# A change to a kernel

A Trainium2 kernel in Tile for eight cores. Each change is traced through the code before it is run; then its result is given, and at the end why.

## The inputs

From the reference program:

~~~python
D_MODEL = 1024
BATCH = 1
SEQ = 1024
DEPTH = 2
HEAD_DIM = 64
SWA_HEADS = 8
SWA_KV_HEADS = 2
SWA_WINDOW = 128
SWA_BLOCK = SWA_WINDOW
RWKV_HEADS = 8
RWKV_DIM = RWKV_HEADS * HEAD_DIM
RWKV_W_LORA = 64
RWKV_A_LORA = 64
RWKV_G_LORA = 128
RWKV_GN_EPS = 64e-5
NSA_HEADS = 16
NSA_KV_HEADS = 4
CMP_LEN = 32
CMP_STRIDE = 16
CMP_HIDDEN = 256
SEL_LEN = 64
N_SEL = 8
NSA_WINDOW = 256
NSA_QBLOCK = 64
N_BRANCH = 3
D_FF = 2816
CONV_WIDTH = 3
NORM_EPS = 1e-6
N_EVEN = (DEPTH + 1) // 2
N_ODD = DEPTH // 2
SWA_Q_COLS = SWA_HEADS * HEAD_DIM
SWA_KV_COLS = SWA_KV_HEADS * HEAD_DIM
SWA_COLS = SWA_Q_COLS + 2 * SWA_KV_COLS
RWKV_SPLITS = (RWKV_DIM, RWKV_DIM, RWKV_DIM, RWKV_W_LORA, RWKV_A_LORA, RWKV_G_LORA)
RWKV_COLS = sum(RWKV_SPLITS)
HY_COLS = SWA_COLS + RWKV_COLS
HY_OUT = SWA_Q_COLS + RWKV_DIM
NSA_KV_COLS = NSA_KV_HEADS * HEAD_DIM
NSA_SPLITS = (NSA_HEADS * HEAD_DIM,) + (NSA_KV_COLS,) * 6 + (NSA_HEADS * N_BRANCH,)
NSA_COLS = sum(NSA_SPLITS)
~~~

The reference program's inputs, by name, type and shape, before any split over the cores:

~~~text
x: bfloat16 [1, 1024, 1024]
mix_pre_g: bfloat16 [2, 1024]
mix_post_g: bfloat16 [2, 1024]
ffn_pre_g: bfloat16 [2, 1024]
ffn_post_g: bfloat16 [2, 1024]
hy_w_in: bfloat16 [1, 1024, 2560]
hy_w_out: bfloat16 [1, 1024, 1024]
swa_sinks: bfloat16 [1, 8]
rwkv_mu: bfloat16 [1, 1792]
rwkv_w0: bfloat16 [1, 512]
rwkv_w2: bfloat16 [1, 64, 512]
rwkv_a0: bfloat16 [1, 512]
rwkv_a2: bfloat16 [1, 64, 512]
rwkv_g2: bfloat16 [1, 128, 512]
rwkv_k_k: bfloat16 [1, 512]
rwkv_k_a: bfloat16 [1, 512]
rwkv_r_k: bfloat16 [1, 8, 64]
rwkv_ln_g: bfloat16 [1, 512]
rwkv_ln_b: bfloat16 [1, 512]
nsa_w_in: bfloat16 [1, 1024, 2608]
nsa_w_out: bfloat16 [1, 1024, 1024]
nsa_cmp_pos_k: bfloat16 [1, 32, 64]
nsa_cmp_w1_k: bfloat16 [1, 32, 64, 256]
nsa_cmp_w2_k: bfloat16 [1, 256, 64]
nsa_cmp_pos_v: bfloat16 [1, 32, 64]
nsa_cmp_w1_v: bfloat16 [1, 32, 64, 256]
nsa_cmp_w2_v: bfloat16 [1, 256, 64]
ffn_w_up: bfloat16 [2, 1024, 5632]
ffn_conv_w: bfloat16 [2, 3, 2816]
ffn_conv_b: bfloat16 [2, 2816]
ffn_w_down: bfloat16 [2, 2816, 1024]
~~~

## The kernel

This version passes the check below. Parts that the changes do not touch are left out, as marked.

~~~python
import contextlib
import numpy as np
import ml_dtypes
from concourse import mybir
import concourse.bass as bass
from concourse.kernels.custom_comms import mesh
from concourse.replica_groups import PhysicalAddress, get_dma_mask_from_physical, logical_to_physical_core_id
BF = mybir.dt.bfloat16
F32 = mybir.dt.float32
I32 = mybir.dt.int32
ACT = mybir.ActivationFunctionType
ALU = mybir.AluOpType
AX = mybir.AxisListType.X
GROUPS = [list(range(8))]
ds = bass.ds
NEG = -1e30
SELV = 3e38
def input_shard_spec():
    return {"x": (None, ("core_a", "core_b", "hbm"), None)}
def _bf(a):
    return np.asarray(a, np.float32).astype(ml_dtypes.bfloat16)
def _tables():
# ... lines 23 to 41 left out
    t["mlow"] = _bf(np.tile((same & (s > u)).astype(np.float32), (1, 4)))
# ... lines 43 to 77 left out
    for g in range(4):
        for r in range(4):
            sl = np.float32(2.0 ** (-8.0 * (4 * g + r + 1) / 16))
            s1 = np.float32(_bf(sl))
            s2 = np.float32(_bf(sl - s1))
            s3 = np.float32(_bf(sl - s1 - s2))
            for a, v in enumerate((s1, s2, s3)):
                qc[g, a + 1, :, r] = v
                qc[g, a + 4, :, r] = v
# ... lines 87 to 120 left out
def kernel(tc, ins, outs):
    nc = tc.nc
    V, S, G, PE, SY = nc.vector, nc.scalar, nc.gpsimd, nc.tensor, nc.sync
# ... lines 124 to 127 left out
    with tc.sbuf_pool(name="st", bufs=1) as st, tc.sbuf_pool(name="w1", bufs=1) as wp, \
# ... lines 129 to 131 left out
        def PM():
            return [pb.tile([128, 512], F32, tag="b", name="psm") for _ in range(2)]
        def PB(shape, dt=F32):
            phase["n"] += 1
            nb = phase["nb"]
            pool = phase["b"] if phase["n"] % (nb + 2) < nb else pb
            return pool.tile(shape, dt, tag="b", name="psb")
        def PD(shape, dt=F32):
            return phase["d"].tile(shape, dt, tag="d", name="psd")
        @contextlib.contextmanager
        def psum(nb, nd):
            with contextlib.ExitStack() as es:
                phase.update(n=0, nb=nb, b=es.enter_context(tc.psum_pool(name="pq", bufs=nb)) if nb else None,
                             d=es.enter_context(tc.psum_pool(name="pd", bufs=nd)) if nd else None)
                yield
        def load_const(n, dt, pre=None, parts=None):
            a = tabs[n]
            src = a[:, :] if pre is None else a[ds(pre, 1)].rearrange("o p f -> p (o f)")
            t = st.tile([src.shape[0], src.shape[1]], dt, name="c_" + n)
            SY.dma_start(out=t[:], in_=src)
            return t
        def mm(out, l, r, a=True, z=True):
            return PE.matmul(out, l, r, start=a, stop=z)
        x = st.tile([128, 1024], F32, name="xres")
        xb = tp.tile([128, 1024], BF, name="xb", tag="b2k", bufs=4)
        SY.dma_start(out=xb[:], in_=ins["x"][0])
        def row_bc(ap, n, name, pool=tp, tag=None):
            t = pool.tile([128, n], BF, name=name, tag=tag or name)
            SY.dma_start(out=t[:], in_=ap.to_broadcast([128, n]) if False else ap.partition_broadcast(128))
            return t
        def grow(nm, l):
            return row_bc(ins[nm][l], 1024, "grow", wp, tag="gpre" if "pre" in nm else "gpost")
        g_mix_pre = grow("mix_pre_g", 0)
        pz = wp.tile([128, 512], BF, name="pz", tag="gpost")
        V.memset(pz[:], 0.0)
        with tc.psum_pool(name="pwu", bufs=1) as pwu:
            pw0 = pwu.tile([128, 512], F32, name="pw0")
# ... lines 169 to 171 left out
        w_in = wp.tile([128, 8, 652], BF, tag="w_up", name="w_in")
        hw = ins["hy_w_in"][0].rearrange("(n p) c -> p n c", p=128)
        g4 = pid // 4
        def win(o, src, n=64):
            return SY.dma_start(out=w_in[:, :, o:o + n], in_=hw[:, :, ds(src, n)])
# ... lines 177 to 182 left out
        w2a = st.tile([128, 64], BF, name="w2a")
# ... lines 184 to 186 left out
        NCOL = 12
        cb16 = st.tile([128, NCOL], BF, name="cb16")
        G.memset(cb16[:], 0.0)
        cols = st.tile([128, NCOL], F32, name="cols")
        omu = st.tile([128, 4], F32, name="omu")
        half = st.tile([128, 2], F32, name="half")
        oka = st.tile([128, 1], F32, name="oka")
        nka = st.tile([128, 1], F32, name="nka")
        b2r = st.tile([128, 2], BF, name="b2r")
        geps = st.tile([128, 1], F32, name="geps")
# ... lines 197 to 199 left out
        def load_cols(dep):
            def put(out, src):
                order(S.dma_start(out=out, in_=src), dep)
            one_ = lambda a: a.rearrange("(p o) -> p o", o=1)
            mu = ins["rwkv_mu"][0]
            m2 = mu[0:1024].rearrange("(h c) -> h c", h=2)
            put(cb16[:, 2:4], mu[1536:1792].rearrange("(c p) -> p c", c=2))
            put(cb16[:, 0:1], m2[:, ds(pac * 64, 64)].unsqueeze(2))
            for c, n in ((4, "rwkv_w0"), (5, "rwkv_a0"), (6, "rwkv_k_k"), (7, "rwkv_k_a")):
                put(cb16[:, c:c + 1], ins[n][0][ds(pac * 64, 64)].unsqueeze(0).to_broadcast([2, 64]).unsqueeze(2))
            put(cb16[64:128, 1:2], one_(mu[ds(1024 + pac * 64, 64)]))
            put(cb16[:, 8:9], ins["rwkv_r_k"][0][ds(pac, 1)].to_broadcast([2, 64]).unsqueeze(2))
            put(cb16[:, 9:10], ins["swa_sinks"][0][ds(pac, 1)].partition_broadcast(128))
# ... lines 213 to 218 left out
        def sync_after(inst, dep):
            tc.add_manual_dep(inst.ins, dep.ins.name,
                              mybir.DependencyInfo(mybir.DependencyClass.Sync, mybir.DependencyReason.DATA),
                              reason="bulk load order")
        def load_wout(src, split, deps=None):
            t = wp.tile([128, 8, 1024], BF, tag="w_out", name="w_out")
            if split:
                for e in range(2):
                    SY.dma_start(out=t[64 * e:64 * e + 64, :, :],
                                 in_=src[512 * e:512 * e + 512, :].rearrange("(n p) c -> p n c", p=64))
            else:
                d = SY.dma_start(out=t[:], in_=src.rearrange("(n p) c -> p n c", p=128))
                if deps is not None:
                    deps.append(d)
            return t
        def load_dn(l, i, deps=None):
            dn = ins["ffn_w_down"][l].rearrange("(r q) c -> q r c", r=8)
            n = 128 if i < 2 else 96
            t = wp.tile([128, 8, 1024], BF, tag="w_out" if i == 2 else "w_dn%d" % i, name="w_dn%d" % i)
            d = SY.dma_start(out=t[0:n], in_=dn[128 * i:128 * i + n])
            if deps is not None:
                deps.append(d)
            return t
        def load_ffn(l, deps=None):
# ... lines 243 to 245 left out
            wu = wp.tile([128, 8, 704], BF, tag="w_up", name="w_up")
            SY.dma_start(out=wu[:, :, 0:352], in_=up[:, :, ds(pid * 352, 352)])
            SY.dma_start(out=wu[:, :, 352:704], in_=up[:, :, ds(2816 + pid * 352, 352)])
            cv16 = wp.tile([128, 3, 4], BF, tag="cv16", name="cv16")
            cv = wp.tile([128, 3, 4], F32, tag="cv", name="cv")
# ... lines 251 to 263 left out
        eps = st.tile([128, 1], F32, name="eps")
        V.memset(eps[:], 1e-6)
        one = st.tile([128, 1], F32, name="one")
        V.memset(one[:], 1.0)
        loaded = [S.preload_act_table_set("natural_log_exp_and_others")]
        def rsqrt(v, n):
            ti = tp.tile([128, 8], I32, name="rs_i")
            y = tp.tile([128, 3, 8], F32, name="rs_y")
            a = tp.tile([128, 2, 8], F32, name="rs_a")
# ... lines 273 to 281 left out
        def halves(ss, src, ns=(0, 1), after=None):
            for n in ns:
                junk = tp.tile([128, 512], BF, name="junk")
                i = S.activation(junk[:], src(n), ACT.Square, accum_out=ss[:, n:n + 1])
                if after is not None:
                    order(i, after)
        def H(t, n):
            return t[:, 512 * n:512 * n + 512]
        def order(inst, dep):
            tc.add_manual_dep(inst.ins, dep.ins.name,
                              mybir.DependencyInfo(mybir.DependencyClass.NoSync, mybir.DependencyReason.DATA),
                              reason="table order")
        def table(name, dep):
            d = S.preload_act_table_set(name)
            order(d, dep)
            loaded[0] = d
        def act(out, src, func, **kw):
            i = S.activation(out, src, func, **kw)
            if loaded[0] is not None:
                order(i, loaded[0])
            return i
        def inv_rms(src, bias, scale=1.0 / 1024):
            l = tp.tile([128, 1], F32, name="q_l")
            r = tp.tile([128, 1], F32, name="q_r")
            act(l[:], src, ACT.Ln, scale=scale, bias=bias)
            return r, act(r[:], l[:], ACT.Exp, scale=-0.5)
        def prep(g, src=None, after=None):
            src = x if src is None else src
            ss = tp.tile([128, 2], F32, name="ssA")
            halves(ss, lambda n: H(src, n), after=after)
            A = tp.tile([128, 1], F32, name="sA")
            V.tensor_tensor(out=A[:], in0=ss[:, 0:1], in1=ss[:, 1:2], op=ALU.add)
            xg = tp.tile([128, 1024], BF, name="xg", tag="xg", bufs=1)
            for n in range(2):
                (V if src is not x else G).tensor_tensor(out=H(xg, n), in0=H(src, n), in1=H(g, n), op=ALU.mult)
            return A, xg
        evac, vevac = [], []
        def spread(srcs, nwarm, pw=None):
            mine = tp.tile([128, 8, 128], BF, name="mine", bufs=1)
            with tc.psum_pool(name="pt", bufs=4) as ptp, contextlib.ExitStack() as es:
                for c in range(4):
                    pt = ptp.tile([128, 2, 128], F32, name="pt")
# ... lines 324 to 331 left out
                if pw is None:
                    pw = es.enter_context(tc.psum_pool(name="pw", bufs=1)).tile([128, 512], F32, name="pw")
                for _ in range(nwarm):
                    mm(pw[:, 0:256], ident[:], mine[:, 0:2, :])
            hT = [wp.tile([128, 8, 2, 128], BF, tag="hT%d" % c, name="hT%d" % c) for c in range(4)]
# ... lines 337 to 343 left out
        def diag(r, r2=None):
            dg = tp.tile([128, 128], BF, name="dg")
            if r2 is None:
                V.tensor_scalar(out=dg[:], in0=ident[:], scalar1=r[:], scalar2=None, op0=ALU.mult)
            else:
                lastdg[0] = V.tensor_scalar(out=dg[:], in0=ident[:], scalar1=r[:], scalar2=r2[:], op0=ALU.mult, op1=ALU.mult)
            return dg
        def gather_first(pre):
            A, xg = pre
            r, ri = inv_rms(A[:], eps[:])
            table("exp_and_others", ri)
            return spread([(xg, diag(r))], 26), ri, evac[-1]
        lastmm = [None]
        HALVES = ((0, 512), (512, 1024))
        PIECES = ((0, 512), (512, 768), (768, 1024))
        def out_proj(pm, lhs, w):
            for a, b in PIECES:
                for kk in range(8):
                    lastmm[0] = mm(pm[a // 512][:, a % 512:a % 512 + b - a], lhs(kk), w[:, kk, a:b], kk == 0, kk == 7)
        def cross(pm, g_post, pre, g_next, func, PIECES=PIECES, nwarm=12):
            mg = tp.tile([128, 1024], F32, name="mg", tag="f4k")
            np_ = len(PIECES)
            ss = tp.tile([128, np_], F32, name="ss")
            h = tp.tile([128, 2], F32, name="q_h")
            with contextlib.ExitStack() as es:
                if g_next is not None:
                    A, xg = pre
                    mgg = tp.tile([128, 1024], BF, name="mgg", tag="b2k", bufs=4)
                    sb = tp.tile([128, np_], F32, name="sb")
                    sc = tp.tile([128, np_], F32, name="sc")
                    Ab = tp.tile([128, 1], F32, name="q_A")
                    V.tensor_scalar(out=Ab[:], in0=A[:], scalar1=1.0 / 1024, scalar2=1e-6, op0=ALU.mult, op1=ALU.add)
                    pw = es.enter_context(tc.psum_pool(name="pw", bufs=1)).tile([128, 512], F32, name="pw")
# ... lines 377 to 379 left out
                for j, (a, b) in enumerate(PIECES):
                    src = pm[a // 512][:, a % 512:a % 512 + b - a]
                    junk = tp.tile([128, 512], BF, name="junk")
                    S.activation(junk[:, 0:b - a], src, ACT.Square, accum_out=ss[:, j:j + 1])
                    V.tensor_tensor(out=mg[:, a:b], in0=src, in1=g_post[:, a:b], op=ALU.mult)
                    if j == 0 and np_ == 2:
                        V.tensor_scalar(out=h[:, 1:2], in0=ss[:, 0:1], scalar1=1.0 / 1024, scalar2=1e-6,
                                        op0=ALU.mult, op1=ALU.add)
                    if j == 1 and np_ == 3:
                        V.tensor_tensor(out=h[:, 0:1], in0=ss[:, 0:1], in1=ss[:, 1:2], op=ALU.add)
                        V.tensor_scalar(out=h[:, 1:2], in0=h[:, 0:1], scalar1=1.0 / 1024, scalar2=1e-6,
# ... lines 391 to 395 left out
                    junk = tp.tile([128, 512], BF, name="junk")
                    S.activation(junk[:, 0:b - a], mg[:, a:b], ACT.Square, accum_out=sc[:, j:j + 1])
                    jk = tp.tile([128, 512], BF, name="junkv")
# ... lines 399 to 403 left out
                t = tp.tile([128, 6], F32, name="q_t")
# ... lines 405 to 415 left out
                d2 = tp.tile([128, 128], BF, name="dg")
# ... lines 417 to 425 left out
        def fl(t):
            return t[:].rearrange("p a b -> p (a b)")
        def proj(ps, w, c0, m, hT, part=None):
            for c in (range(4) if part is None else (part,)):
                for hf in range(2):
                    for k in range(2):
                        mm(ps[0:m, hf, :], w[:, 2 * c + k, c0:c0 + m], hT[c][:, 4 * hf:4 * hf + 4, k, :],
                           c + k == 0, c == 3 and k == 1)
        def proj2(w, hT, c0, c1, m=128):
            ps = [PD([128, 2, 512]), PD([128, 2, 512])]
            for part in range(4):
                for p_, c in zip(ps, (c0, c1)):
                    proj(p_, w, c, m, hT, part)
            return ps
        def layer0(hT):
            stage = contextlib.ExitStack()
            with tc.sbuf_pool(name="l0", bufs=1) as L, tc.sbuf_pool(name="l0t", bufs=2) as lt, stage:
                stage.enter_context(psum(0, 3))
                TAGS = dict(thw="u1", Apa="u1", tha="u2", Apb="u2", ld="u3", ATa="u3", Lc="u4", ATb="u4",
                            lo="u5", Xa="u5", vT="u6", Xb="u6")
                def T(shape, name, dt=BF):
                    return L.tile(shape, dt, name=name, tag=TAGS.get(name, name))
                def project(c0):
                    p_ = PD([128, 2, 512])
                    proj(p_, w_in, c0, 128, hT)
                    return p_
                def shifted(p_, ci, name):
                    ta = tp.tile([128, 1024], F32, name="ta", tag="f4k")
                    tb = tp.tile([128, 1024], F32, name="tb", tag="f4k")
                    S.activation(ta[:], fl(p_), ACT.Copy, scale=omu[:, ci:ci + 1])
                    S.activation(tb[:], fl(p_), ACT.Copy, scale=cols[:, ci:ci + 1])
                    o = T([128, 1024], name)
                    G.tensor_tensor(out=o[:, 1:1024], in0=ta[:, 1:1024], in1=tb[:, 0:1023], op=ALU.add)
                    G.tensor_copy(o[:, 0:1], ta[:, 0:1])
                    return o
                ps, ps_lo = proj2(w_in, hT, 0, 384)
                t1 = tp.tile([128, 1024], F32, name="t1", tag="f4k")
# ... lines 463 to 467 left out
                t1 = tp.tile([128, 1024], F32, name="t1", tag="f4k")
# ... lines 469 to 518 left out
                EP = T([128, 8, 65], "EP")
                G.memset(EP[:, :, 0:1], 1.0)
                S.activation(EP[:, :, 1:65], v8(Lc), ACT.Exp)
                EN = T([128, 512], "EN")
                S.activation(EN[:], Lc[:], ACT.Exp, scale=-1.0)
                EC = T([128, 8], "EC", F32)
# ... lines 525 to 528 left out
                AR = T([128, 4, 2, 128], "AR")
# ... lines 530 to 568 left out
                X = [T([128, 8, 128], "Xa"), T([128, 8, 128], "Xb")]
# ... lines 570 to 572 left out
                def chunk(h, lhs, j, dst, m, eng):
                    hr = slice(64 * h, 64 * h + 64)
                    p_ = PB([128, 4, 128])
                    for q in range(4):
                        mm(p_[:, q, :], lhs[hr, 128 * q:128 * q + 128], AR[hr, q, j, :])
                    o = dst[:, 4 * h:4 * h + 4, :]
                    if eng is V:
                        V.tensor_tensor(out=o, in0=p_[:], in1=m, op=ALU.mult)
                    else:
                        S.activation(o, p_[:], ACT.Copy)
                        G.tensor_tensor(out=o, in0=o, in1=m, op=ALU.mult)
# ... lines 584 to 616 left out
                def side_gate():
                    gl = gl_sh
                    ti_ = S.activation(gl[:], gl[:], ACT.Tanh, scale=0.5)
                    table("natural_log_exp_and_others", ti_)
                    G.tensor_scalar(out=gl[:], in0=gl[:], scalar1=0.5, scalar2=0.5, op0=ALU.mult, op1=ALU.add)
                    sg["g"] = gl
                gt = T([128, 8, 64], "gt")
                bon = T([128, 2, 4], "bon", F32)
                def side_bonus():
                    pg = PB([128, 8, 64])
                    for i in range(8):
                        mm(pg[:, i, :], sg["g"][:, 128 * i:128 * i + 128], g2[:])
                    S.activation(gt[:], pg[:], ACT.Copy)
                    rkk = T([128, 512], "rkk")
                    G.tensor_tensor(out=rkk[:], in0=kp[:], in1=r[:], op=ALU.mult)
                    pbo = PB([128, 4, 2])
                    for q in range(4):
                        mm(pbo[:, q, :], rkk[:, 128 * q:128 * q + 128], b2r[:])
                    V.tensor_copy(bon[:].rearrange("p h q -> p q h"), pbo[:])
# ... lines 636 to 638 left out
                def side_diag():
                    G.tensor_tensor(out=dE[:], in0=ident[0:64, 0:64].unsqueeze(1).to_broadcast([64, 16, 64]),
                                    in1=ECj[:].rearrange("p a b -> p (a b)").unsqueeze(2).to_broadcast([64, 16, 64]),
                                    op=ALU.mult)
                def side_affine():
                    lb = lambda t: t[:].unsqueeze(1).to_broadcast([128, 8, 64])
                    G.tensor_tensor(out=G1[:], in0=gt[:], in1=lb(lng), op=ALU.mult)
                    G.tensor_tensor(out=G2[:], in0=Vt[:, :, 64:128],
                                    in1=bon[:].rearrange("p a b -> p (a b)").unsqueeze(2).to_broadcast([128, 8, 64]),
                                    op=ALU.mult)
                    G.tensor_tensor(out=G2[:], in0=G2[:], in1=lb(lnb), op=ALU.add)
                    G.tensor_tensor(out=G2[:], in0=G2[:], in1=gt[:], op=ALU.mult)
                def side_incl(lhs, dst):
                    for h in range(2):
                        chunk(h, lhs, 1, dst, mask(m1, 1), S)
# ... lines 654 to 683 left out
                X = X[xi]
# ... lines 685 to 688 left out
                RT = T([64, 8, 128], "RT")
                O = T([128, 8, 128], "O")
# ... lines 691 to 693 left out
                def trans(dst, er, e, flip, eng=V):
                    p_ = PB([64, 8, 64])
                    for ti in range(8):
                        l, r_ = X[er, ti, 0:64], Btok[er, ti, :]
                        mm(p_[:, ti, :], *((r_, l) if flip else (l, r_)))
                    V.tensor_tensor(out=dst[:], in0=p_[:], in1=dE[:, e:16:2, :], op=ALU.add)
                def inflow(dst, er):
                    p_ = PB([64, 8, 64])
                    for ti in range(8):
                        mm(p_[:, ti, :], Btok[er, ti, :], X[er, ti, 64:128], True, False)
                        mm(p_[:, ti, :], Ktok[er, ti, :], Vc[er, ti, :], False, True)
                    S.activation(dst[:], p_[:], ACT.Copy)
                def pair():
                    pc = PB([64, 8, 64])
                    for ti in range(7):
                        mm(pc[:, ti, :], P1[:, ti, :], P2T[:, ti, :])
                    V.tensor_copy(Pc[:, 0:7], pc[:, 0:7])
                    pn = PB([64, 8, 64])
                    for ti in range(7):
                        mm(pn[:, ti, :], i64, N2[:, ti, :], True, False)
                        mm(pn[:, ti, :], P2T[:, ti, :], N1[:, ti, :], False, True)
                    S.activation(Nc[:, 0:7], pn[:, 0:7], ACT.Copy)
                    G.tensor_copy(Se[:, 1, :], Nc[:, 0, :])
                def step(j):
                    pc = PB([64, 64])
                    mm(pc[:], i64, Nc[:, j, :], True, False)
                    mm(pc[:], Pc[:, j, :], Se[:, j, :], False, True)
                    V.tensor_copy(Se[:, j + 1, :], pc[:])
                def odd(h):
                    po = PB([64, 4, 64])
                    for q in range(4):
                        ti = 4 * h + q
                        mm(po[:, q, :], i64, N1[:, ti, :], True, False)
                        mm(po[:, q, :], P1T[:, ti, :], Se[:, ti, :], False, True)
                    S.activation(So[:, 4 * h:4 * h + 4], po[:], ACT.Copy)
                def fill_rt(h):
                    pr = PB([64, 4, 128])
                    for q in range(4):
                        ti = 4 * h + q
                        mm(pr[:, q, :], X[:, ti, 0:64], AMr[:, ti, :], True, False)
                        mm(pr[:, q, :], ident[:, 64 * h:64 * h + 64], AR[:, q, 1, :], False, True)
                    S.activation(RT[:, 4 * h:4 * h + 4, :], pr[:], ACT.Copy)
# ... lines 736 to 740 left out
                def fill_s(a):
                    sw["s%d" % a] = pS = PD([128, 4, 256])
                    for b in range(4):
                        i = 4 * a + b
                        mm(pS[:, b, :], qT[:, 128 * i:128 * i + 128], kT[:, 128 * i:128 * i + 256], True, False)
                        bo = 256 if i == 0 else 0
                        mm(pS[:, b, :], ident[:], swab[:, bo:bo + 256], False, True)
                def fill_m(p):
                    pS = sw["s%d" % (p // 2)]
                    i, b = 2 * p, 2 * (p % 2)
                    n2 = negm[:, i:i + 2]
                    V.reduce_max(n2, pS[:, b:b + 2, :], axis=AX)
                    V.tensor_scalar(out=n2, in0=n2, scalar1=sink, scalar2=-1.0, op0=ALU.max, op1=ALU.mult)
                    for j in range(2):
                        act(Pm[:, i + j, :], pS[:, b + j, :], ACT.Exp, bias=negm[:, i + j:i + j + 1],
                            accum_out=sm[:, i + j:i + j + 1])
                def fill_sum():
                    es = T([128, 8], "es", F32)
                    act(es[:], negm[:], ACT.Exp, bias=sink)
                    V.tensor_tensor(out=sm[:], in0=sm[:], in1=es[:], op=ALU.add)
                    V.reciprocal(rec[:], sm[:])
                def fill_pt(a):
                    pT = PD([128, 8, 128], BF)
                    for b in range(4):
                        for e in range(2):
                            PE.transpose(pT[:, 2 * b + e, :], Pm[:, 4 * a + b, 128 * e:128 * e + 128], ident[:])
                    PT = lt.tile([128, 8, 128], BF, name="swaPT")
                    S.activation(PT[:], pT[:], ACT.Copy)
                    sw[a] = PT
                def fill_o(a):
                    pO = PD([128, 4, 64])
                    for b in range(4):
                        i = 4 * a + b
                        if i > 0:
                            mm(pO[:, b, :], sw[a][:, 2 * b, :], Vt[:, i - 1, 0:64], True, False)
                        mm(pO[:, b, :], sw[a][:, 2 * b + 1, :], Vt[:, i, 0:64], i == 0, True)
                    V.tensor_tensor(out=O[:, 4 * a:4 * a + 4, 0:64], in0=pO[:],
                                    in1=rec[:, 4 * a:4 * a + 4].unsqueeze(2).to_broadcast([128, 4, 64]), op=ALU.mult)
                def out_half(h):
# ... lines 780 to 787 left out
                    ysq = lt.tile([128, 4, 64], F32, name="ysq")
                    S.activation(ysq[:], py[:], ACT.Square)
                    var = lt.tile([128, 4], F32, name="var")
# ... lines 791 to 793 left out
                    yc = lt.tile([128, 4, 64], F32, name="yc")
# ... lines 795 to 797 left out
                os_ = tp.tile([128, 8, 128], BF, name="os_", tag="b2k", bufs=4)
                def send_half(h):
                    pt = PB([128, 4, 128], BF)
                    for i in range(4):
                        PE.transpose(pt[:, i, :], O[:, 4 * h + i, :], ident[:])
                    if h == 0:
                        S.activation(os_[:, 0:4], pt[:], ACT.Copy)
                    else:
                        V.tensor_copy(os_[:, 4:8], pt[:])
# ... lines 807 to 840 left out
                orc = tp.tile([128, 8, 128], BF, name="orc", tag="b2k", bufs=4)
# ... lines 842 to 845 left out
        def ffn_layer(f, hT):
            wu, cv, wd = f["wu"], f["cv"], f["wd"]
            recs = []
            for i in range(3):
# ... lines 850 to 855 left out
                c1 = tp.tile([128, 1024], F32, name="c1", tag="f4k")
# ... lines 857 to 863 left out
                ge = tp.tile([128, 1024], BF, name="ge", tag="b2k", bufs=4)
# ... lines 865 to 868 left out
                ac = tp.tile([128, 8, 128], BF, name="ac", tag="b2k", bufs=4)
                V.tensor_tensor(out=ac[0:m].rearrange("p a b -> p (a b)"), in0=fl(pv)[0:m], in1=ge[0:m], op=ALU.mult)
                rc = tp.tile([128, 8, 128], BF, name="rc", tag="rc%d" % i, bufs=1)
# ... lines 872 to 875 left out
            def dn(i, kk, a, b):
                m = 128 if i < 2 else 96
                return mm(pm[a // 512][:, a % 512:a % 512 + b - a], recs[i][0:m, kk, :], wd[i][0:m, kk, a:b],
                          i == 0 and kk == 0, i == 2 and kk == 7)
            for i in range(2):
                for kk in range(8):
                    for n in range(2):
                        last = dn(i, kk, 512 * n, 512 * n + 512)
                    if i == 1 and kk == 4:
                        mid = last
            for a, b in HALVES:
# ... lines 887 to 897 left out
        g2 = st.tile([128, 64], BF, name="g2")
# ... lines 899 to 916 left out
        nw = wp.tile([128, 8, 652], BF, tag="w_up", name="w_in")
# ... lines 918 to 924 left out
        with tc.sbuf_pool(name="l1", bufs=1) as L, tc.sbuf_pool(name="l1t", bufs=2) as np1:
            def T(shape, name, dt=BF):
                return L.tile(shape, dt, name=name)
            def LC(n, dt, pre=None, rows=None, dst=None):
                a = tabs[n]
                src = a[:, :] if pre is None else a[ds(pre, 1)].rearrange("o p f -> p (o f)")
                if dst is None:
                    t = T([src.shape[0], src.shape[1]], "c_" + n, dt)
                    dst = t[:]
                else:
                    t = None
                late(SY.dma_start(out=dst, in_=src))
                return t
            def late(d):
                sync_after(d, early)
            parS = pid % 2
            Q = T([128, 4, 4, 128], "Q")
            ksT = T([128, 1024], "ksT")
            kwT = T([128, 1280], "kwT")
            kcT = T([128, 64], "kcT")
            LC("qcon", BF, gq, dst=Q[64:128].rearrange("p a b c -> p (a b c)"))
            LC("kcon", BF, dst=ksT[64:128, :])
            LC("kwcon", BF, dst=kwT[64:128, :])
            LC("kccon", BF, dst=kcT[64:128, :])
            tri = LC("tri", BF, parS)
            triT = LC("triT", BF, parS)
            cm = LC("cm", BF, parS)
            fo = LC("fo", F32, parS)
            cbk = LC("cb", F32, parS)
            wm = LC("wm", BF)
            wmT = LC("wmT", BF)
            V.memset(kwT[0:64, 0:256], 0.0)
            V.memset(kcT[0:64, :], 0.0)
            zer = T([1, 320], "zer")
            V.memset(zer[:], 0.0)
            w1s, w2s, poss = [], [], []
            for nm in ("k", "v"):
                w1 = T([128, 16, 256], "cw1" + nm)
                late(SY.dma_start(out=w1[:], in_=ins["nsa_cmp_w1_" + nm][0].rearrange("(m l) d f -> (l d) m f", l=2)))
                w2 = T([128, 2, 64], "cw2" + nm)
                late(SY.dma_start(out=w2[:], in_=ins["nsa_cmp_w2_" + nm][0].rearrange("(a p) d -> p a d", p=128)))
                po = T([128, 16], "cpo" + nm)
                pa = ins["nsa_cmp_pos_" + nm][0].rearrange("(m l) d -> l d m", l=2)
                for l in range(2):
                    late(SY.dma_start(out=po[64 * l:64 * l + 64, :], in_=pa[l]))
                w1s.append(w1)
                w2s.append(w2)
                poss.append(po)
            pbias = T([128, 4], "pbias", F32)
            with tc.psum_pool(name="pbi", bufs=1) as pbi:
                pp_ = pbi.tile([128, 4], F32, name="pp")
                for a in range(2):
                    for fh in range(2):
                        for m in range(16):
                            last = mm(pp_[:, 2 * a + fh:2 * a + fh + 1], w1s[a][:, m, 128 * fh:128 * fh + 128],
                                      poss[a][:, m:m + 1], m == 0, m == 15)
                            order(last, lastmm[0])
                lastmm[0] = last
                hT = cross(pm, g_post, pre, g_next, "gelu_apprx_tanh_and_others", HALVES, 6)
                order(V.tensor_copy(pbias[:], pp_[:]), vevac[-1])
            hTd = [t[:].rearrange("p (i w) k t -> p w i k t", w=2) for t in hT]
            with psum(2, 2):
                ps, ps2 = proj2(nw, hT, 256, 384)
                kc2 = [T([128, 1024], "kc2"), T([128, 1024], "vc2")]
                for a in range(2):
                    sr = fl(ps)[64 * a:64 * a + 64, :]
                    first = V.tensor_copy(kc2[a][0:64, :], sr)
                    S.activation(kc2[a][64:128, 0:1023], sr[:, 1:1024], ACT.Copy)
                g_mix_post = grow("mix_post_g", 1)
                with_dep = []
                g_next = grow("ffn_pre_g", 1)
                pre = prep(g_next)
                w_out = load_wout(ins["nsa_w_out"][0], False, with_dep)
                ffn = load_ffn(1, with_dep)
                for d in with_dep:
                    sync_after(d, first)
                V.tensor_copy(ksT[0:64, :], fl(ps2)[0:64, :])
                S.activation(kwT[0:64, 256:1280], fl(ps2)[64:128, :], ACT.Copy)
                for m in range(2):
                    pq = PB([128, 512])
                    for k in range(8):
                        mm(pq[:], nw[:, k, 128 * m:128 * m + 128], hTd[k // 2][:, ds(par, 1), :, k % 2, :], k == 0, k == 7)
                    for e in range(2):
                        dst = Q[0:64, :, 2 * m + e, :]
                        src = pq[64 * e:64 * e + 64, :].rearrange("p (i t) -> p i t", i=4)
                        if e == 0:
                            V.tensor_scalar(out=dst, in0=src, scalar1=0.125, scalar2=None, op0=ALU.mult)
                        else:
                            S.activation(dst, src, ACT.Copy, scale=0.125)
                wide = lambda t: t.rearrange("p (a b) -> p a b", b=128)[:, 0:3:2, :]
                def win_steps():
                    for i in range(4):
                        mx = np1.tile([128, 4], F32, name="wmx")
                        for r in range(4):
                            pS = PB([128, 384])
                            mm(pS[:], Q[:, i, r, :], kwT[:, ds(par * 128 + 256 * i, 384)], True, False)
                            mm(wide(pS[:]), ident[:], wide(wm[:]), False, True)
                            V.reduce_max(mx[:, r:r + 1], pS[:], axis=AX)
                            yield
                        nw_ = np1.tile([128, 4], BF, name="nwm")
                        V.tensor_scalar(out=nw_[:], in0=mx[:], scalar1=-1.0, scalar2=None, op0=ALU.mult)
                        ps_ = PB([1, 4, 128])
                        for r in range(4):
                            mm(ps_[:, r, :], nw_[:, r:r + 1], ident[:])
                        S.activation(Q[64:65, i], ps_[:], ACT.Copy)
                wins = win_steps()
                vcm = T([64, 64], "vcm")
                for a in range(2):
                    hd = T([128, 2, 63], "hd%d" % a)
                    ph = PB([128, 2, 63])
                    for fh in range(2):
                        for m in range(16):
                            if m % 8 == 0:
                                next(wins, None)
                            mm(ph[:, fh, :], w1s[a][:, m, 128 * fh:128 * fh + 128], kc2[a][:, 2 * m:2 * m + 993:16],
                               m == 0, m == 15)
                    for fh in range(2):
                        hdi = act(hd[:, fh, :], ph[:, fh, :], ACT.Gelu_apprx_tanh, bias=pbias[:, 2 * a + fh:2 * a + fh + 1])
                    po = PB([64, 64])
                    for fh in range(2):
                        if a == 0:
                            mm(po[:, 0:63], w2s[0][:, fh, :], hd[:, fh, :], fh == 0, fh == 1)
                        else:
                            mm(po[0:63, :], hd[:, fh, :], w2s[1][:, fh, :], fh == 0, fh == 1)
                    if a == 0:
                        V.tensor_copy(kcT[0:64, 0:63], po[:, 0:63])
                    else:
                        V.tensor_copy(vcm[0:63, :], po[0:63, :])
                pg = PB([128, 4, 12])
                for i in range(4):
                    next(wins, None)
                    for k in range(8):
                        mm(pg[:, i, :], hTd[k // 2][:, ds(par, 1), i, k % 2, :], nw[:, k, 640:652], k == 0, k == 7)
                gate = T([128, 4, 12], "gate", F32)
                gti = act(gate[:], pg[:], ACT.Tanh, scale=0.5)
                order(gti, hdi)
                table("natural_log_exp_and_others", gti)
                V.tensor_scalar(out=gate[:], in0=gate[:], scalar1=0.5, scalar2=0.5, op0=ALU.mult, op1=ALU.add)
                ps = PD([128, 2, 512])
                for c in range(4):
                    next(wins, None)
                    proj(ps, nw, 512, 128, hT, c)
                for _ in wins:
                    pass
                vv = T([128, 1024], "vv")
                V.tensor_copy(vv[:, 0:512], ps[:, 0, :])
                S.activation(vv[:, 512:1024], ps[:, 1, :], ACT.Copy)
                VS = T([128, 8, 65], "VS")
                VW = T([128, 10, 65], "VW")
                G.memset(VW[:, 0:2, :], 0.0)
                G.memset(VW[:, :, 64:65], 1.0)
                G.memset(VS[:, :, 64:65], 1.0)
                pv = PB([128, 8, 128], BF)
                for i in range(8):
                    PE.transpose(pv[:, i, :], vv[:, 128 * i:128 * i + 128], ident[:])
                V.tensor_copy(VS[:, :, 0:64], pv[:, :, 0:64])
                S.activation(VW[:, 2:10, 0:64], pv[:, :, 64:128], ACT.Copy)
            osd = T([128, 8, 2, 128], "osd")
            with tc.psum_pool(name="ps", bufs=3) as psp, tc.psum_pool(name="pm", bufs=2) as pmp, \
                    tc.psum_pool(name="pi", bufs=1) as pip:
                bc = lambda a, n=64: a.unsqueeze(len(a.shape)).to_broadcast([*a.shape, n])
                gt4 = gate[:].rearrange("p i (r b) -> p b i r", b=3)
                oacc = T([128, 16, 64], "oacc", F32)
                owin = T([128, 16, 64], "owin", F32)
                NM = [T([128, 4, 17], "NM%d" % i) for i in range(4)]
                for i in range(4):
                    V.memset(NM[i][:], 0.0)
                cs = {}
                def M(shape, dt=F32):
                    return pmp.tile(shape, dt, tag="m", name="psm2")
                def I(shape, dt=F32):
                    return pip.tile(shape, dt, tag="i", name="psi")
                def cmp_scores(b):
                    pc = M([128, 2, 4, 64])
                    for j in range(2):
                        i = 2 * b + j
                        mm(pc[:, j], ident[:], cm[:, 64 * i:64 * i + 64].unsqueeze(1).to_broadcast([128, 4, 64]), True, False)
                        for r in range(4):
                            mm(pc[:, j, r, :], Q[:, i, r, :], kcT[:, :], False, r == 3)
                    nm = np1.tile([128, 8], F32, name="cnm")
                    pcv = pc[:].rearrange("p j r c -> p (j r) c")
                    V.reduce_max(nm[:], pcv, axis=AX)
                    V.tensor_scalar(out=nm[:], in0=nm[:], scalar1=-1e20, scalar2=None, op0=ALU.max)
                    e4 = np1.tile([128, 8, 64], F32, name="e4")
                    V.tensor_tensor(out=e4[:], in0=pcv, in1=bc(nm[:]), op=ALU.subtract)
                    act(e4[:], e4[:], ACT.Exp)
                    sm = np1.tile([128, 8], F32, name="csm")
                    V.reduce_sum(sm[:], e4[:], axis=AX)
                    V.tensor_scalar(out=sm[:], in0=sm[:], scalar1=0.5, scalar2=None, op0=ALU.max)
                    V.reciprocal(sm[:], sm[:])
                    pnb = np1.tile([128, 8, 64], BF, name="pnb")
                    G.tensor_tensor(out=pnb[:], in0=e4[:], in1=bc(sm[:]), op=ALU.mult)
                    cs[b] = (e4, sm, pnb)
                def cmp_select():
                    e4, sm, _ = cs[1]
                    e5 = np1.tile([128, 2, 4, 64], F32, name="e5", bufs=1)
                    V.tensor_tensor(out=e5[:].rearrange("p j r c -> p (j r) c"), in0=e4[:], in1=bc(sm[:]), op=ALU.mult)
                    pgs = np1.tile([128, 2, 65], F32, name="pgs", bufs=1)
                    V.memset(pgs[:, :, 0:1], 0.0)
                    V.reduce_sum(pgs[:, :, 1:65], e5[:].rearrange("p j r c -> p j c r"), axis=AX)
                    imp = np1.tile([128, 2, 16], F32, name="imp", bufs=1)
                    imb = np1.tile([128, 2, 16], F32, name="imb", bufs=1)
                    V.reduce_sum(imp[:], pgs[:, :, 1:65].rearrange("p j (a b) -> p j a b", b=4), axis=AX)
                    V.reduce_sum(imb[:], pgs[:, :, 0:64].rearrange("p j (a b) -> p j a b", b=4), axis=AX)
                    V.tensor_tensor(out=imp[:], in0=imp[:], in1=imb[:], op=ALU.add)
                    f2 = lambda t: t[:, 32:64].rearrange("p (j a) -> p j a", j=2)
                    V.tensor_tensor(out=imp[:], in0=imp[:], in1=f2(fo), op=ALU.add)
                    m8 = np1.tile([128, 2, 8], F32, name="m8", bufs=1)
                    for j in range(2):
                        V.max(out=m8[:, j, :], in_=imp[:, j, :])
                    for j in range(2):
                        V.match_replace(out=imb[:, j, :], in_to_replace=m8[:, j, :], in_values=imp[:, j, :], imm_value=SELV)
                    V.tensor_scalar(out=imb[:], in0=imb[:], scalar1=1e38, scalar2=NEG, op0=ALU.is_lt, op1=ALU.mult)
                    for j in range(2):
                        V.tensor_tensor(out=NM[2 + j][:, :, 1:17], in0=imb[:, j].unsqueeze(1).to_broadcast([128, 4, 16]),
                                        in1=cbk[:, 32 + 16 * j:48 + 16 * j].unsqueeze(1).to_broadcast([128, 4, 16]), op=ALU.min)
                        put_sel(2 + j)
                def put_sel(i):
                    ps_ = I([17, 4, 128])
                    for r in range(4):
                        mm(ps_[:, r, :], NM[i][:, r, :], ident[:])
                    S.activation(Q[96:113, i], ps_[:], ACT.Copy)
                def cmp_out(b):
                    _, _, pnb = cs[b]
                    pct = I([64, 8, 128], BF)
                    for r in range(8):
                        PE.transpose(pct[:, r, :], pnb[:, r, :], ident[:])
                    pcs = np1.tile([64, 8, 128], BF, name="pcs")
                    S.activation(pcs[:], pct[:], ACT.Copy)
                    poc = M([128, 8, 64])
                    for r in range(8):
                        mm(poc[:, r, :], pcs[0:63, r, :], vcm[0:63, :])
                    V.tensor_tensor(out=oacc[:, 8 * b:8 * b + 8].rearrange("p (i r) c -> p i r c", i=2),
                                    in0=poc[:].rearrange("p (i r) c -> p i r c", i=2),
                                    in1=bc(gt4[:, 0, 2 * b:2 * b + 2, :]), op=ALU.mult)
                def sel_max(i):
                    nk = 256 * (i + 1)
                    nc_ = (nk + 511) // 512
                    mx = np1.tile([128, 4, 2], F32, name="smx")
                    for r in range(4):
                        for c in range(nc_):
                            n0 = 512 * c
                            w = min(512, nk - n0)
                            last = c == nc_ - 1
                            pS = M([128, 512])
                            mm(pS[:, 0:w], Q[:, i, r, :], ksT[:, n0:n0 + w], True, not last)
                            if last:
                                mm(pS[:, w - 256:w], ident[:], tri[:], False, True)
                            V.reduce_max(mx[:, r, c:c + 1], pS[:, 0:w], axis=AX)
                            yield
                    if nc_ == 2:
                        V.tensor_tensor(out=mx[:, :, 0], in0=mx[:, :, 0], in1=mx[:, :, 1], op=ALU.max)
                    V.tensor_scalar(out=NM[i][:, :, 0], in0=mx[:, :, 0], scalar1=-1.0, scalar2=None, op0=ALU.mult)
                    put_sel(i)
                def soft_pv(i, kind):
                    nb = 3 if kind == 2 else 2 * (i + 1)
                    st_ = {}
                    def scores(b):
                        if b == 0 and kind == 1:
                            oa = oacc[:, 4 * i:4 * i + 4]
                            G.tensor_tensor(out=oa, in0=oa, in1=owin[:, 4 * i:4 * i + 4], op=ALU.add)
                        pS = psp.tile([128, 4, 128], F32, tag="s", name="pss")
                        if kind == 2:
                            lhs = kwT[:, ds(par * 128 + (256 * i + 128 * b), 128)]
                            mk = {0: 0, 2: 1}.get(b)
                            mt = wmT
                        else:
                            lhs = ksT[:, 128 * b:128 * b + 128]
                            mk = b - 2 * i if b >= 2 * i else None
                            mt = triT
                        mm(pS[:], lhs, Q[:, i, :, :], True, mk is None)
                        if mk is not None:
                            mm(pS[:], ident[:], mt[:, 128 * mk:128 * mk + 128].unsqueeze(1).to_broadcast([128, 4, 128]),
                               False, True)
                        P = np1.tile([128, 4, 128], BF, name="Pexp", bufs=4)
                        act(P[:], pS[:], ACT.Exp)
                        return P
                    def product(b, P):
                        if b == 0:
                            st_["po"] = po = pb.tile([128, 4, 65], F32, tag="b", name="po")
                            mm(po[:].rearrange("p a b -> p (a b)"), zer[:, 0:128], zer[:, 0:260], True, False)
                        po = st_["po"]
                        for r in range(4):
                            rhs = VW[:, ds(par + (2 * i + b), 1), :] if kind == 2 else VS[:, b, :]
                            mm(po[:, r, :], P[:, r, :], rhs, False, b == nb - 1 and r == 3)
                        if b < nb - 1:
                            return
                        sc = np1.tile([128, 4], F32, name="sc%d" % kind)
                        V.reciprocal(sc[:], po[:, :, 64])
                        V.tensor_tensor(out=sc[:], in0=sc[:], in1=gt4[:, kind, i, :], op=ALU.mult)
                        oa = oacc[:, 4 * i:4 * i + 4]
                        if kind == 2:
                            V.tensor_tensor(out=owin[:, 4 * i:4 * i + 4], in0=po[:, :, 0:64], in1=bc(sc[:]), op=ALU.mult)
                            return
                        ot = np1.tile([128, 4, 64], F32, name="ot%d" % kind)
                        V.tensor_tensor(out=ot[:], in0=po[:, :, 0:64], in1=bc(sc[:]), op=ALU.mult)
                        ob = np1.tile([128, 256], BF, name="ob")
                        V.tensor_tensor(out=ob[:].rearrange("p (a b) -> p a b", b=64), in0=oa, in1=ot[:], op=ALU.add)
                        pot = I([128, 2, 128], BF)
                        for m in range(2):
                            PE.transpose(pot[:, m, :], ob[:, 128 * m:128 * m + 128], ident[:])
                        V.tensor_copy(osd[:, 2 * i:2 * i + 2], pot[:].unsqueeze(1).to_broadcast([128, 2, 2, 128]))
                    return [(scores, product, b) for b in range(nb)]
                pend = []
                def run(jobs, depth=2):
                    for sc_, pr, b in jobs:
                        pend.append((pr, b, sc_(b)))
                        if len(pend) > depth:
                            pr_, b_, P_ = pend.pop(0)
                            pr_(b_, P_)
                def weave(steps, jobs):
                    steps, n = list(steps), len(jobs)
                    done = 0
                    for j in range(n):
                        run(jobs[j:j + 1])
                        while done < (len(steps) * (j + 1) + n - 1) // n:
                            fn, arg = steps[done]
                            if arg is None:
                                fn()
                            else:
                                next(fn, None)
                            done += 1
                def maxima(i):
                    g_ = sel_max(i)
                    return [(g_, 0)] * (4 * ((256 * (i + 1) + 511) // 512) + 1)
                one_ = lambda f, *a: [(lambda: f(*a), None)]
                cmp_scores(1)
                weave(maxima(0) + one_(cmp_select), soft_pv(0, 2) + soft_pv(1, 2))
                weave(one_(cmp_scores, 0) + one_(cmp_out, 1) + maxima(1) + one_(cmp_out, 0), soft_pv(2, 2) + soft_pv(3, 2))
                weave(maxima(3), soft_pv(0, 1) + soft_pv(1, 1))
                weave(maxima(2), soft_pv(3, 1))
                run(soft_pv(2, 1))
                while pend:
                    pr_, b_, P_ = pend.pop(0)
                    pr_(b_, P_)
                warm = psp.tile([128, 512], F32, tag="s", name="warm")
                for _ in range(8):
                    mm(warm[:], ident[:], osd[:, 4:6])
            orv = T([128, 8, 2, 128], "orv")
            mesh.tile_mesh_alltoall_device(tc, orv[:].rearrange("p s a b -> p s (a b)"),
                                           osd[:].rearrange("p s a b -> p s (a b)"), replica_groups=GROUPS)
            pm = PM()
            orw = orv[:].rearrange("p (g w) a b -> p w g a b", w=2)
            out_proj(pm, lambda kk: orw[:, ds(par, 1), kk // 2, kk % 2, :], w_out)
            hT = cross(pm, g_mix_post, pre, g_next, "gelu_apprx_tanh_and_others")
        g_post = grow("ffn_post_g", 1)
        fin = tail.enter_context(tc.sbuf_pool(name="fin", bufs=1))
        xa = [fin.tile([128, 4, 512], BF, name="xa%d" % n) for n in range(4)]
        for t in xa:
            G.memset(t[:], 0.0)
        with psum(0, 3):
            pm, last, early = ffn_layer(ffn, hT)
        for d in ffn["late"]:
            sync_after(d, early)
        mg, r1 = cross(pm, g_post, None, None, None, HALVES)
        xo = [tp.tile([128, 512], BF, name="xo%d" % n, bufs=1) for n in range(2)]
        for n in range(2):
            V.scalar_tensor_tensor(out=xo[n][:], in0=H(mg, n), scalar=r1[:], in1=H(x, n), op0=ALU.mult, op1=ALU.add)
        with tc.collective(replica_groups=GROUPS, shared_outs=[t[:] for t in xa], sems=4) as cc:
            for arm in tc.SwitchCoreId([mybir.EngineType.Pool]):
                rank = arm.logical % 8
                phys = [logical_to_physical_core_id(arm.logical - rank + r, arm.node_id_4) for r in range(8)]
                root = PhysicalAddress.from_phys(phys[0], node_id=arm.node_id_4)
                masks = [get_dma_mask_from_physical(p, phys[0]) for p in phys]
                g = rank // 4
                for n in range(2):
                    cc.remote_dma(xa[2 * g + n][:, rank % 4, :], xo[n][:], remote_sem=cc.sems[2 * g + n], pid=root.pnc,
                                  routing_id=root.rid, dma_engine_mask=masks[rank])
                if rank == 0:
                    for k in range(4):
                        cc.wait_inc(cc.sems[k], sum(bin(m).count("1") for m in masks[4 * (k // 2):4 * (k // 2) + 4]),
                                    acquire=[xa[k][:]])
        o = outs[0][0].rearrange("(r p) d -> p r d", p=128)
        for k in (0, 2, 1, 3):
            SY.dma_start(out=o[:, 4 * (k // 2):4 * (k // 2) + 4, 512 * (k % 2):512 * (k % 2) + 512], in_=xa[k][:])
~~~

## The check

Each version is built for the chip and then run in the instruction-level simulator with its race detector on. The run must end, and the outputs must be finite and agree with the reference within bounds. A version can fail by a data race, a semaphore race, a deadlock, NaN or inf, wrong values, a read of memory that it has not written, or a refusal by the build. The simulator fills memory that was never written with NaN and refuses most reads of bytes that still belong to an earlier tile. Tile gives a tile its slot at its first write; tiles of one tag take their slots in the order in which the code first writes them, while other ready work may be reordered; a deadlock over slots is found when the kernel is built.

## Change 1, to the kernel above

~~~diff
--- before.py
+++ after.py
@@ -1138,7 +1138,6 @@
                     for j in range(2):
                         V.tensor_tensor(out=NM[2 + j][:, :, 1:17], in0=imb[:, j].unsqueeze(1).to_broadcast([128, 4, 16]),
                                         in1=cbk[:, 32 + 16 * j:48 + 16 * j].unsqueeze(1).to_broadcast([128, 4, 16]), op=ALU.min)
-                        put_sel(2 + j)
                 def put_sel(i):
                     ps_ = I([17, 4, 128])
                     for r in range(4):
@@ -1249,10 +1248,14 @@
                     return [(g_, 0)] * (4 * ((256 * (i + 1) + 511) // 512) + 1)
                 one_ = lambda f, *a: [(lambda: f(*a), None)]
                 cmp_scores(1)
-                weave(maxima(0) + one_(cmp_select), soft_pv(0, 2) + soft_pv(1, 2))
-                weave(one_(cmp_scores, 0) + one_(cmp_out, 1) + maxima(1) + one_(cmp_out, 0), soft_pv(2, 2) + soft_pv(3, 2))
-                weave(maxima(3), soft_pv(0, 1) + soft_pv(1, 1))
-                weave(maxima(2), soft_pv(3, 1))
+                weave(maxima(0), soft_pv(0, 2))
+                cmp_select()
+                weave(one_(cmp_scores, 0), soft_pv(1, 2))
+                s3 = soft_pv(3, 1)
+                weave(one_(put_sel, 2) + one_(put_sel, 3) + maxima(3) + one_(cmp_out, 1), soft_pv(2, 2) + soft_pv(3, 2))
+                weave(maxima(1) + one_(cmp_out, 0), s3[:4])
+                weave(maxima(2), s3[4:] + soft_pv(0, 1))
+                run(soft_pv(1, 1))
                 run(soft_pv(2, 1))
                 while pend:
                     pr_, b_, P_ = pend.pop(0)
~~~

### Trace

1. The diff, in order.
   - Hunk 1 removes `put_sel(2 + j)` from `cmp_select`. That touches one `I` PSUM tile (tag "i") per call and `Q[96:113, 2+j]`.
   - Hunk 2 reorders the schedule. `weave(maxima(0), soft_pv(0, 2))` comes first, and then `cmp_select()` is called directly.
   - `cmp_scores(0)` is woven with `soft_pv(1, 2)`.
   - `s3 = soft_pv(3, 1)` is built as a list of eight jobs.
   - `put_sel(2)`, `put_sel(3)`, `maxima(3)` and `cmp_out(1)` are woven with `soft_pv(2, 2) + soft_pv(3, 2)`.
   - `maxima(1)` and `cmp_out(0)` go with `s3[:4]`; `maxima(2)` goes with `s3[4:] + soft_pv(0, 1)`.
   - `run(soft_pv(1, 1))` is new, and `run(soft_pv(2, 1))` stays. The data touched include `Q`, `NM`, `oacc`, `owin`, and the PSUM tags "m", "i", "s" and "b".

2. Removed `put_sel`. Does `sel_max(3)` still see the selection mask? Under `cmp_select`, `NM[2 + j][:, :, 1:17]` is written for both j. The third weave has steps `put_sel(2)`, `put_sel(3)`, nine of `maxima(3)`, and `cmp_out(1)`: 12 steps over 6 jobs, so `(12*(j+1)+5)//6` gives 2, 4, ..., 12. Job 0 runs both `put_sel` calls, and the first `sel_max(3)` matmul comes with job 1. `NM[i]` column 0 is still zero from `V.memset(NM[i][:], 0.0)` at that point, as before. The mask is in `Q` before it is used.

3. Step counts of the generators. For i=3, nk=1024 and `nc_`=2, so there are eight yields and a ninth `next` that runs the tail with the second `put_sel(3)`. For i=0 there are 4+1=5 steps over 3 jobs, with limits 2, 4, 5. For i=1 there are 5, plus `cmp_out(0)`, over 4 jobs: limits 2, 3, 5, 6. For i=2, nk=768 gives 9 steps over 6 jobs: 2, 3, 5, 6, 8, 9. Every tail is reached.

4. Do the selected jobs find their `Q[96:113, i]` ready? `s3` needs block 3, whose tail ran as step 11 of the third weave. `soft_pv(0, 1)` needs block 0 from the first weave, `soft_pv(1, 1)` block 1 from the fourth, and `soft_pv(2, 1)` block 2 from the fifth. All precede their readers.

5. Compressed branch. `cmp_scores(1)` makes `cs[1]`, `cmp_select` reads its `e4` and `sm`, `cmp_scores(0)` takes the second of two `np1` buffers, and `cmp_out(1)` reads `pnb` of `cs[1]` later. Two tiles per name fit `bufs=2`. `cmp_out(1)` writes `oacc[:, 8:16]` as step 12 of the third weave; `cmp_out(0)` writes `oacc[:, 0:8]` as the last step of the fourth. The readers of `oacc` rows 0:4 and 4:8 are `soft_pv(0, 1)` and `soft_pv(1, 1)`, both after it.

6. Splitting `s3`: does the slice break the shared `st_["po"]`? The closures come from one call, so `s3[4:]` uses the same `st_`. Products drain in job order, b=0 to b=7, and no other job's product comes between them. The accumulator is one tile in one order.

7. The window sum `owin`. Its only writer is in `product`, behind `if b < nb - 1: return`: for kind 2, `V.tensor_tensor(out=owin[:, 4 * i:4 * i + 4], ...)` runs at b=2. Its only reader is in `scores`: `if b == 0 and kind == 1:` then `G.tensor_tensor(out=oa, in0=oa, in1=owin[:, 4 * i:4 * i + 4], op=ALU.add)`. Does each write come before its read in the code's order, given that products lag scores?

8. Run the queue by hand. `run` executes `pend.append((pr, b, sc_(b)))`, which evaluates `sc_(b)` first, and pops one only `if len(pend) > depth` with depth 2. Once filled, two products remain pending after every job.
   - After the first weave: (0,2) b=1 and b=2 are pending.
   - After the second: (1,2) b=1 and b=2; `owin[:, 0:4]` is written.
   - In the third, job 2 (block 2, b=2) leaves (2,2) b=1, b=2. Jobs 3, 4, 5 are (3,2) b=0, 1, 2; they pop (2,2) b=1, (2,2) b=2 and (3,2) b=0. `owin[:, 8:12]` is written. Pending at the end: (3,2) b=1 and (3,2) b=2.

9. Fourth weave, first job: `run(jobs[0:1])` with `s3[0]`. `scores(0)` of kind 1, i=3 runs at once and adds `owin[:, 12:16]` into `oacc[:, 12:16]`. The product that writes `owin[:, 12:16]`, (3,2) b=2, is still second in `pend`. Job 0 pops (3,2) b=1 afterwards, and job 1 pops (3,2) b=2. So the read is traced before the only write.

10. Could anything have filled those bytes? `owin = T([128, 16, 64], "owin", F32)` gets no memset; rows 0:4, 4:8 and 8:12 were written, 12:16 were not. That is 4*64*4 = 1024 bytes per partition. Could scheduling save it? The read precedes the write in the code, so the tracked dependency is write-after-read: the late write waits for the read, which fixes the wrong order instead of curing it. In the older order `soft_pv(3, 1)` came after two whole kind 1 blocks, so the product had drained.

11. What the read meets. `owin` lies in pool "l1", opened after pool "l0" closed, so its bytes either still carry an earlier tile's data, which the simulator refuses, or were never written and hold NaN. Either is a read of memory not written for this tile. If it were let through as NaN, the NaN would go through `oa` into `ob` and `osd`.

12. Remaining places. `soft_pv(0, 1)` starts its scores with `s3` products pending, but its `owin[:, 0:4]` is long written; blocks 1 and 2 likewise. The engines, operand shapes and memories of every moved call are unchanged, and no space grows.

13. Weighing: the read of `owin[:, 12:16]` before its write holds on every schedule and is the sole fault found. The forecast is a refused read of unwritten or foreign bytes; a NaN report is the nearest alternative.

Verdict before the run: it reads memory that it has not written, or goes out of bounds (chance of passing: 3 in 100).

### Result

The version read memory that it had not written, or went out of bounds.

~~~text
concourse.bass_interp.WorkerFailure: Worker process crashed during simulation: 1 (exit code 1), 2 (exit code 1), 3 (exit code 1), 4 (exit code 1), 5 (exit code 1), 6 (exit code 1), 7 (exit code 1), 8 (exit code 1)
Worker 1 raised RuntimeError: Attempt to read data for sbuf tensor owin_2241 (id: 268) accessed memory that's potentially conflicting with
- G2_615 (line 447, id: 113)
(The other workers' errors are in this exception's `raised`, and on stderr.)
~~~

## Trying a fix

Steps 9 to 11 found this fault. `owin_2241` (id 268) is the tile whose `owin[:, 12:16]` is read early; `G2_615` (line 447, id 113) is the earlier tile still owning bytes there. Block 3's window jobs must precede block 2's, so the queue's lag falls on `owin[:, 8:12]`.

~~~diff
--- before.py
+++ after.py
@@ -1253,5 +1253,5 @@
                 weave(one_(cmp_scores, 0), soft_pv(1, 2))
                 s3 = soft_pv(3, 1)
-                weave(one_(put_sel, 2) + one_(put_sel, 3) + maxima(3) + one_(cmp_out, 1), soft_pv(2, 2) + soft_pv(3, 2))
+                weave(one_(put_sel, 2) + one_(put_sel, 3) + maxima(3) + one_(cmp_out, 1), soft_pv(3, 2) + soft_pv(2, 2))
                 weave(maxima(1) + one_(cmp_out, 0), s3[:4])
                 weave(maxima(2), s3[4:] + soft_pv(0, 1))
~~~

Job 4 of the third weave, counted from 0, now pops (3,2) b=2 and writes `owin[:, 12:16]` before `s3[0]` reads it. The lagging products are (2,2) b=1 and b=2, drained by two jobs of the fourth weave, long before `soft_pv(2, 1)` reads rows 8:12. Six jobs, twelve steps and all tile counts stay the same. The remaining risk is a second fault hidden behind the first; none was found, so a pass is likely. Chance of passing: 92 in 100.

The patched version passed the check.

The pass confirms that draining (3,2) b=2 before `s3[0]` removes the refused read; the patched version was not run on a chip. The patch cures the order and gives up only block 2's place before block 3 among the window jobs. "Block 3's window jobs must precede block 2's" is too strong: any two jobs, other than block 3's own selected ones, between (3,2) b=2 and `s3[0]` would also drain the writer.

## Why change 1 failed

The rule comes from the code of `run`: a score is evaluated at once, while the last two products stay in `pend`. Where a score reads what a product writes, that product must therefore have been popped earlier.

Before the change, six jobs of blocks 0 and 1 preceded `soft_pv(3, 1)`, and the second of them drained the write of `owin[:, 12:16]`.

On a chip (not run), the Pool add would take leftover bytes into `oacc` and on into `osd`. The late write is only made to follow the read, so the result would be wrong there too.

The trace in hindsight. The forecast was right. Steps 8 and 9 decided it, and they hold: the queue counts recount from the code.

The result settles step 11's either-or: the bytes still belonged to an earlier tile, so the read was refused before any NaN could spread. The patched version changes only the order of two window blocks in the third weave and keeps the rest of the reordering, which supports steps 2 to 6 and 12 in the simulator. The deciding order rested on no left-out line.

To carry over. When jobs in a software pipeline with delayed products are reordered, check each read made in the early stage against the products still pending. An operand that an earlier job's late stage writes must be read late too, or enough jobs must stand between them, or the queue must be drained before the read.
